# A change to a kernel

A Trainium2 kernel in Tile. Each change is traced through the code before it is run; then its result is given, and at the end why.

## The inputs

From the reference program:

~~~python
D_MODEL = 2048
BATCH = 1
SEQ = 1024
DEPTH = 2
HEAD_DIM = 128
WIDTH_A = D_MODEL // 2
WIDTH_B = D_MODEL // 2
N_HEADS_A = WIDTH_A // HEAD_DIM
N_HEADS_B = WIDTH_B // HEAD_DIM
CHUNK = 128
Q_BLOCK = 128
SSM_WIDTH = D_MODEL // 2
SSM_GROUP = 16
SSM_GROUPS = SSM_WIDTH // SSM_GROUP
SSM_STATE = 64
EPS = 1e-6
DT_MIN = 1e-3
DT_MAX = 1e-1
kernel_name = "hybrid_sgu_stickbreak_s5_adaln"
_drawn_inputs = setup_inputs
def setup_inputs(seed: int = 0) -> dict:
    key = jax.random.key(seed)
    ks = jax.random.split(key, 24)
    n_even = (DEPTH + 1) // 2
    n_odd = DEPTH // 2
    d = D_MODEL
    nrm = jax.random.normal
    w_in_ab_cols = 3 * WIDTH_A + 4 * WIDTH_B
    log_dt = jax.random.uniform(ks[20], (n_odd, SSM_GROUPS), minval=math.log(DT_MIN), maxval=math.log(DT_MAX))
    n_idx = jnp.arange(SSM_STATE, dtype=jnp.float32)
    return {
        "x": nrm(ks[0], (BATCH, SEQ, d)),
        "c": nrm(ks[1], (BATCH, d)),
        "ln_pre_g": 1.0 + 0.02 * nrm(ks[2], (DEPTH, d)),
        "ln_post_g": 1.0 + 0.02 * nrm(ks[3], (DEPTH, d)),
        "w_mod": nrm(ks[4], (DEPTH, d, 3 * d)) * d ** -0.5,
        "b_mod": 0.02 * nrm(ks[5], (DEPTH, 3 * d)),
        "w_in_ab": nrm(ks[6], (n_even, d, w_in_ab_cols)) * d ** -0.5,
        "w_out_ab": nrm(ks[7], (n_even, WIDTH_A + WIDTH_B, d)) * (WIDTH_A + WIDTH_B) ** -0.5,
        "sgu_norm_g": 1.0 + 0.02 * nrm(ks[8], (n_even, WIDTH_A)),
        "sgu_w": nrm(ks[9], (n_even, N_HEADS_A, CHUNK, CHUNK)) * CHUNK ** -0.5,
        "sgu_b": 1.0 + 0.02 * nrm(ks[10], (n_even, N_HEADS_A, CHUNK)),
        "w_in_ssm": nrm(ks[11], (n_odd, d, 2 * SSM_WIDTH)) * d ** -0.5,
        "w_out_ssm": nrm(ks[12], (n_odd, SSM_WIDTH, d)) * SSM_WIDTH ** -0.5,
        "lam_re": -0.5 + 0.01 * nrm(ks[13], (n_odd, SSM_GROUPS, SSM_STATE)),
        "lam_im": math.pi * n_idx + 0.01 * nrm(ks[14], (n_odd, SSM_GROUPS, SSM_STATE)),
        "b_re": nrm(ks[15], (n_odd, SSM_GROUPS, SSM_STATE, SSM_GROUP)) * (2 * SSM_GROUP) ** -0.5,
        "b_im": nrm(ks[16], (n_odd, SSM_GROUPS, SSM_STATE, SSM_GROUP)) * (2 * SSM_GROUP) ** -0.5,
        "c_re": nrm(ks[17], (n_odd, SSM_GROUPS, SSM_GROUP, SSM_STATE)) * (2 * SSM_STATE) ** -0.5,
        "c_im": nrm(ks[18], (n_odd, SSM_GROUPS, SSM_GROUP, SSM_STATE)) * (2 * SSM_STATE) ** -0.5,
        "d_skip": nrm(ks[19], (n_odd, SSM_WIDTH)),
        "log_dt": log_dt,
        "w_glu": nrm(ks[21], (n_odd, SSM_WIDTH, SSM_WIDTH)) * SSM_WIDTH ** -0.5,
        "b_glu": 0.02 * nrm(ks[22], (n_odd, SSM_WIDTH)),
    }
def setup_inputs(seed=0):
    import zlib
    import numpy as np
    out = dict(_drawn_inputs(seed))
    spreads = {}
    factors = {'ln_pre_g': 2.723,
     'ln_post_g': 3.915,
     'sgu_norm_g': 144.712,
     'sgu_b': 86.394,
     'lam_re': 200.0,
     'b_glu': 8.0,
     'lam_im': 16.772,
     'b_re': 30.496,
     'b_im': 27.74,
     'c_re': 28.632,
     'c_im': 30.802,
     'log_dt': 21.604}
    for name, (base, spread) in spreads.items():
        noise = np.random.default_rng([zlib.crc32(name.encode()), seed]).standard_normal(out[name].shape)
        drawn = base * np.exp(spread * noise) if base else spread * noise
        out[name] = __import__('jax').numpy.asarray(drawn.astype(out[name].dtype))
    for name, factor in factors.items():
        out[name] = (out[name] * factor).astype(out[name].dtype)
    return out
~~~

## The kernel

This version passes the check below. Parts that the changes do not touch are left out, as marked.

~~~python
import math
from contextlib import ExitStack, nullcontext
import concourse.bass as bass
import concourse.tile as tile
from concourse import mybir
from concourse._compat import with_exitstack
from concourse.masks import make_identity
F32 = mybir.dt.float32
F32R = mybir.dt.float32r
BF16 = mybir.dt.bfloat16
AF = mybir.ActivationFunctionType
ALU = mybir.AluOpType
PSUM = bass.MemoryType.PSUM
DRAM = bass.MemoryType.DRAM
D = 2048
L = 1024
KT = 16
HD = 128
EPS = 1e-6
PE = mybir.EngineType.PE
class TableOrder:
    def __init__(self, nc, tc):
        self.nc, self.tc = nc, tc
        self.group = None
        self.last = []
        self.first = None
    def begin(self, group):
        if group == self.group:
            return
        self.group = group
        self.prev = self.last[-8:]
        self.last = []
        self.first = None
        if group == "explog":
            with ExitStack() as st:
                for p in self.prev:
                    st.enter_context(self.tc.issue_after(p))
                r = self.nc.scalar.preload_act_table_set("natural_log_exp_and_others")
            self.first = r.ins
    def act(self, out, in_, func, **kw):
        with ExitStack() as st:
            if self.first is not None:
                st.enter_context(self.tc.issue_after(self.first))
            else:
                for p in self.prev:
                    st.enter_context(self.tc.issue_after(p))
            r = self.nc.scalar.activation(out, in_, func, **kw)
        if self.first is None:
            self.first = r.ins
        self.last.append(r.ins)
        return r
@with_exitstack
def hybrid_trunk(ctx: ExitStack, tc: tile.TileContext, x, c, ln_pre_g, ln_post_g, w_mod, b_mod,
                 w_in_ab, w_out_ab, sgu_norm_g, sgu_w, sgu_b, w_in_ssm, w_out_ssm,
                 lam_re, lam_im, b_re, b_im, c_re, c_im, d_skip, log_dt, w_glu, b_glu, out):
    nc = tc.nc
    V, S, G, T = nc.vector, nc.scalar, nc.gpsimd, nc.tensor
    dma = nc.sync.dma_start
    tab = TableOrder(nc, tc)
    def hi_prio(n=4000):
        return tc.high_priority(offset=min(n, tc.cur_priority))
    def pool(name, bufs=1, **kw):
        return tc.tile_pool(name=name, bufs=bufs, reuse_waits="tile", **kw)
    const = ctx.enter_context(tc.tile_pool(name="const", bufs=1))
    dram = ctx.enter_context(tc.tile_pool(name="dram", bufs=1, space=DRAM))
    wp = ctx.enter_context(tc.tile_pool(name="wp", bufs=3))
# ... lines 67 to 69 left out
    ps_t = ctx.enter_context(tc.tile_pool(name="ps_t", bufs=1, space=PSUM))
    ps_o = ctx.enter_context(tc.tile_pool(name="ps_o", bufs=1, space=PSUM))
# ... lines 72 to 75 left out
    cat_d = dram.tile([16, 128, L], F32, name="cat_d")
    x1_d = dram.tile([8, 128, D], F32, name="x1_d")
    gg_d = dram.tile([3, D], F32, name="gg_d")
    u_d = dram.tile([8, 128, 1024], F32, name="u_d")
    z_d = dram.tile([8, 128, L], F32, name="z_d")
    g_d = dram.tile([8, 128, L], F32, name="g_d")
    wb_d = dram.tile([8, 128, 2048], F32, name="wb_d")
    wc_d = dram.tile([8, 128, 8, 128], F32, name="wc_d")
    kk_d = dram.tile([64, 16, 256], F32, name="kk_d")
    et_d = dram.tile([8, 128, 8, 256], F32, name="et_d")
    ident = const.tile([128, 128], F32, name="ident")
    make_identity(nc, ident)
    ones = const.tile([128, 1], F32, name="ones")
    V.memset(ones, 1.0)
    cols = const.tile([128, 128], F32, name="cols")
    cond = const.tile([128, KT], F32, name="cond")
    asc = const.tile([128, 2, KT], F32, name="asc")
# ... lines 93 to 118 stand in the diff
    SGUG = cols[:, 112:120]
    BGLU = cols[:, 120:128]
    def rstd_from(ss, n, cnt, pool, name):
        r = pool.tile([128, n], F32, tag=name, name=name)
        v = pool.tile([128, n], F32, tag=name + "v", name=name + "v")
        t = pool.tile([128, n], F32, tag=name + "t", name=name + "t")
        V.tensor_scalar(out=v, in0=ss, scalar1=1.0 / cnt, scalar2=EPS, op0=ALU.mult, op1=ALU.add)
        tab.act(r, v, AF.Ln)
        tab.act(r, r, AF.Exp, scale=-0.5)
        V.tensor_tensor(out=t, in0=r, in1=r, op=ALU.mult)
        V.tensor_tensor(out=t, in0=t, in1=v, op=ALU.mult)
# ... lines 130 to 139 stand in the diff
            t = pool.tile([128, n], F32, tag="sct", name="sct")
            V.tensor_tensor(out=t, in0=ps_scale, in1=BSC[layer][:, ks], op=ALU.add)
            V.scalar_tensor_tensor(out=asc[:, layer, ks], in0=t, scalar=1.0, in1=GPRE[layer][:, ks],
                                   op0=ALU.add, op1=ALU.mult)
        if ps_shift is not None:
            V.tensor_tensor(out=shf[:, layer, ks], in0=ps_shift, in1=BSH[layer][:, ks], op=ALU.add)
    def matvec(acc, m, k):
        if k == 0:
            V.tensor_scalar(out=acc, in0=m, scalar1=cond[:, k:k + 1], scalar2=None, op0=ALU.mult)
        else:
            V.scalar_tensor_tensor(out=acc, in0=m, scalar=cond[:, k:k + 1], in1=acc, op0=ALU.mult, op1=ALU.add)
    RAW, SUB = 1024, 512
    def split(h, lo, r, eng=V):
        S.activation(h, r, AF.Copy)
        eng.tensor_tensor(out=lo, in0=r, in1=h, op=ALU.subtract)
    def load_raw(parts, ncols, dma=dma):
        raw = wp.tile([128, RAW], F32, tag="wraw", name="wraw")
        rv = raw.rearrange("p (k n) -> p k n", n=ncols)
        for k, c0, src in parts:
            dma(out=rv[:, k:k + src.shape[1], c0:c0 + src.shape[2]], in_=src)
        return raw
    st = {}
    def load_w(parts, ncols, eng=V, raw=None, dma_=dma):
        if raw is None:
            with hi_prio():
                raw = load_raw(parts, ncols, dma_)
        for i in range(RAW // SUB):
            with hi_prio():
                h = wp.tile([128, SUB], F32R, tag="whi", name="whi")
                lo = wp.tile([128, SUB], F32R, tag="wlo", name="wlo")
                split(h, lo, raw[:, i * SUB:(i + 1) * SUB], eng)
            yield h.rearrange("p (k n) -> p k n", n=ncols), lo.rearrange("p (k n) -> p k n", n=ncols)
    def mm3(ps, sh, sl, mh, ml, first, last):
        T.matmul(ps, sh, mh, start=first, stop=False)
        T.matmul(ps, sh, ml, start=False, stop=False)
        T.matmul(ps, sl, mh, start=False, stop=last)
    def gemm(nk, ncols, src, banks, evac, name, pre=None, eng=V):
        ps = [mm_tile(name) for _ in banks]
        kr, ks = RAW // ncols, SUB // ncols
        k0 = 0
        for ci in range(nk // kr):
            if pre is not None:
                pre(ci)
            for wh, wl in load_w(src(ci * kr, (ci + 1) * kr), ncols, eng):
                if k0 + ks < nk:
                    for kk in range(ks):
                        for b, (wd, f) in enumerate(banks):
                            mm3(ps[b][:, :wd], *f(k0 + kk, wh[:, kk], wl[:, kk]), k0 + kk == 0, False)
                else:
                    for b, (wd, f) in enumerate(banks):
                        for kk in range(ks):
                            mm3(ps[b][:, :wd], *f(k0 + kk, wh[:, kk], wl[:, kk]), k0 + kk == 0, kk == ks - 1)
                        with hi_prio():
                            evac(b, ps[b])
                k0 += ks
# ... lines 195 to 197 left out
    def src_ab(s0, s1, h):
        def src(k0, k1):
            if s1 is None:
                return [(0, 0, w7[:, k0:k1, s0, h * 128:(h + 2) * 128])]
            return [(0, i * 128, w7[:, k0:k1, s, h * 128:(h + 1) * 128]) for i, s in enumerate((s0, s1))]
        return src
    def opT(k, wh, wl, cb, hf):
        cs = slice(cb * 128, (cb + 1) * 128)
        return wh[:, cs], wl[:, cs], hTh[hf][:, k, :], hTl[hf][:, k, :]
    def banks_T(halves):
        return [(512, lambda k, wh, wl, cb=cb, hf=hf: opT(k, wh, wl, cb, hf)) for cb in range(2) for hf in halves]
    def banks_N(hf):
        res = []
        for t in range(4):
            def f(k, wh, wl, t=t):
                s = slice(t * 128, (t + 1) * 128)
                return hTh[hf][:, k, s], hTl[hf][:, k, s], wh, wl
            res.append((256, f))
        return res
    first = ((6, None), (3, 4), (0, 2))
    pq_stack = ctx.enter_context(ExitStack())
    pq = pq_stack.enter_context(pool("pq"))
    pu = pq_stack.enter_context(pool("pu"))
    pv = pq_stack.enter_context(pool("pv"))
    wv0 = w_mod[0].rearrange("(k p) n -> p k n", p=128)
    def perm(t):
        return t.rearrange("p (j n) -> p n j", j=8)
    def new_bz():
        st["bz"] = [pq.tile([128, L], F32, tag=f"bz{i}", name=f"bz{i}") for i in range(2)]
    def new_qk():
        st["q"], st["k"] = (pq.tile([128, L], F32, tag=n, name=n) for n in "qk")
    def new_uz():
        st["u"], st["z"] = (pu.tile([128, L], F32, tag=n, name=n) for n in ("u", "zg"))
    def evac_bz(cb, hf, ps):
        S.activation(perm(st["bz"][cb])[:, hf * 64:(hf + 1) * 64, :], ps.rearrange("p (n j) -> p n j", j=8), AF.Copy)
    def evac_qk(cb, hf, ps):
        S.activation(st["qk"[cb]][:, hf * 512:(hf + 1) * 512], ps, AF.Copy,
                     scale=(1.0 / math.sqrt(HD) if cb == 0 else 1.0))
    def evac_uz(cb, hf, ps):
        S.activation(st["uz"[cb]][:, hf * 512:(hf + 1) * 512], ps, AF.Copy)
    def proj_T(h, s0, s1, ev, name, halves=((0, 1),), eng=V):
        for hs in halves:
            def evac(b, ps, hs=hs):
                cb, hf = divmod(b, len(hs))
                ev(cb, hs[hf], ps)
            gemm(KT, 256, src_ab(s0, s1, h), banks_T(hs), evac, f"{name}{h}e", None, eng)
    def new_v():
        st["av"] = pv.tile([128, 8, 128], F32, tag="av", name="av")
        st["v"] = pv.tile([128, 8, 128], F32, tag="v", name="v", bufs=2)
    def proj_v(h, hf):
        av, v = st["av"], st["v"]
        def evac(b, ps):
            S.activation(av[:, hf * 4 + b, :], ps[:, 0:128], AF.Copy)
# ... lines 251 to 263 stand in the diff
                S.activation(junk, xt[:, t, :], AF.Square, accum_out=ss[:, t:t + 1])
            r = rstd_from(ss, 4, D, p0, f"r{n}")
            for t in range(4):
                if t % 2:
# ... lines 268 to 274 stand in the diff
            for i in range(4):
                T.transpose(pz[:, i * 128:(i + 1) * 128], xt[:, i, cs], ident)
            sc, sh = asc[:, 0, k:k + 1], shf[:, 0, k:k + 1]
            hi = hTh[hf][:, k, :]
            S.activation(hi, pz, AF.Identity, scale=sc, bias=sh)
            full = xt[:, :, cs]
# ... lines 281 to 340 stand in the diff
                last = dma(out=xb[:, t, :], in_=x[0, (4 + t) * 128:(5 + t) * 128, :])
        x_norm(xb, rb[:, 0:2048], 1)
        hTh[1] = big_tile(1, [128, KT, 512], F32R, "hTh1")
        hTl[1] = big_tile(1, [128, KT, 512], F32R, "hTl1")
        new_v()
        proj_v(0, 0)
        xbank = [ps_z.tile([128, 512], F32, tag="z", name="xT") for _ in range(2)]
        with hi_prio():
            for k in range(KT):
                h_tile(1, k, xb, xbank[k % 3] if k % 3 < 2 else ps_t.tile([128, 512], F32, tag="t", name="xT"))
        proj_T(0, *first[0], evac_bz, "bz", ((1,),))
        proj_T(0, *first[1], evac_qk, "qk", ((1,),))
        proj_v(0, 1)
    with pool("pa") as pa, pool("pst") as pst, pool("pat", 2) as pat, ExitStack() as pm_stack:
        pm = pm_stack.enter_context(pool("pm"))
        rows2 = pm.tile([128, 512], F32, tag="mraw", name="rows2", bufs=4)[0:64, 0:128]
        for i in range(2):
            dma(out=rows2[16 * i:16 * i + 16], in_=flat_rows(b_mod[i, 4096:6144], 16))
        dma(out=rows2[32:64], in_=ln_post_g.rearrange("l (r p) -> (l r) p", p=128))
        ps2 = ps_t.tile([128, 64], F32, tag="t", name="cols_ps")
        T.transpose(ps2, rows2, ident[0:64, 0:64])
# ... lines 362 to 367 left out
        def mod_chunk(layer, n0):
            acc = pm.tile([128, 512], F32, tag="macc", name="macc")
            wv = w_mod[layer].rearrange("(k p) n -> p k n", p=128)
            for k in range(KT):
                m = pm.tile([128, 512], F32, tag="mraw", name="mraw", bufs=4)
                dma(out=m, in_=wv[:, k, n0:n0 + 512])
                matvec(acc, m, k)
            part, q = n0 // D, (n0 % D) // 512
            row = part == 2 or (layer == 1 and part == 1)
            if row:
                ps = ps_t.tile([128, 4], F32, tag="t", name="gate_ps")
                col_sums(ps, acc, 4)
                r = layer if part == 2 else 2
                g = gates[:, r * 16 + q * 4:r * 16 + q * 4 + 4]
                ks = slice(q * 4, (q + 1) * 4)
                V.tensor_tensor(out=g, in0=ps, in1=(GATEB if part == 2 else BSC)[layer][:, ks], op=ALU.add)
                V.scalar_tensor_tensor(out=g, in0=g, scalar=0.0 if part == 2 else 1.0,
                                       in1=(GPOST if part == 2 else GPRE)[layer][:, ks], op0=ALU.add, op1=ALU.mult)
            else:
                ps = ps_t.tile([128, 4], F32, tag="t", name="cs")
                col_sums(ps, acc, 4)
                scale_shift(layer, slice(q * 4, (q + 1) * 4), ps if part == 1 else None, ps if part == 0 else None, pm)
        def sgu_scale(h):
            av = st["av"]
            ss = pa.tile([128, 8], F32, tag="ssg", name="ssg")
            jk = pa.tile([128, 128], BF16, tag="sgj", name="sgj")
            for t in range(8):
                S.activation(jk, av[:, t, :], AF.Square, accum_out=ss[:, t:t + 1])
            r = rstd_from(ss, 8, HD, pa, "rsg")
            V.tensor_tensor(out=av, in0=av, in1=r.unsqueeze(2).to_broadcast([128, 8, 128]), op=ALU.mult)
        def sgu_mix(h):
            av = st["av"]
            with hi_prio():
                wr = pa.tile([128, 128], F32, tag="sw", name="sw")
                G.dma_start(out=wr, in_=sgu_w[0, h])
                G.affine_select(out=wr, in_=wr, pattern=[[-1, 128]], base=0, channel_multiplier=1,
                                compare_op=ALU.is_ge, fill=0.0)
                pw = ps_t.tile([128, 128], F32, tag="t", name="sgw")
                T.transpose(pw, wr, ident)
# ... lines 407 to 409 left out
                G.dma_start(out=bb, in_=sgu_b[0, h].partition_broadcast(128))
            s = pa.tile([128, L], F32, tag="sg", name="sg")
            st["s"] = s
            for hf in range(2):
                pz = ps_z.tile([128, 512], F32, tag="z", name="sg_ps")
                for i in range(4):
                    T.matmul(pz[:, i * 128:(i + 1) * 128], av[:, hf * 4 + i, :], wt, start=True, stop=True)
                V.scalar_tensor_tensor(out=s[:, hf * 512:(hf + 1) * 512].rearrange("p (a b) -> p a b", a=4),
                                       in0=pz.rearrange("p (a b) -> p a b", a=4), scalar=SGUG[:, h:h + 1],
                                       in1=bb.unsqueeze(1).to_broadcast([128, 4, 128]), op0=ALU.mult, op1=ALU.add)
        def sgu_out(h):
            u, z, s = st["u"], st["z"], st["s"]
# ... lines 422 to 424 left out
            dma(out=cat_d[h], in_=u)
        def attention(h):
            q, kT, v, bz = st["q"], st["k"], st["v"], st["bz"][h % 2]
            for i in range(8):
                nk = (i + 1) * 128
                units = [(512, nk), (0, 512)] if nk > 512 else [(0, nk)]
                oT = ps_o.tile([128, 128], F32, tag="o", name="oT")
                carry = 0.0
                nb_done = 0
                for (k0, k1) in units:
                    w = k1 - k0
                    diag = k1 == nk
                    z = ps_z.tile([128, 512], F32, tag="z", name="z")
                    T.matmul(z[:, :w], q[:, i * 128:(i + 1) * 128], kT[:, k0:k1], start=True, stop=True)
                    a = pat.tile([128, 512], F32, tag="sp", name="sp")
                    tab.act(a[:, :w], z[:, :w], AF.Abs)
                    tab.act(a[:, :w], a[:, :w], AF.Exp, scale=-1.0)
                    tab.act(a[:, :w], a[:, :w], AF.Ln, bias=1.0)
                    V.scalar_tensor_tensor(out=a[:, :w], in0=z[:, :w], scalar=0.0, in1=a[:, :w], op0=ALU.max, op1=ALU.add)
                    if diag:
                        G.affine_select(out=a[:, w - 128:w], in_=a[:, w - 128:w], pattern=[[-1, 128]], base=0,
                                        channel_multiplier=1, compare_op=ALU.is_gt, fill=0.0)
                    b = pat.tile([128, 512], F32, tag="wt", name="wt")
                    rev = slice(None, None, -1)
                    V.tensor_tensor_scan(out=b[:, :w][:, rev], data0=ones.to_broadcast([128, w]), data1=a[:, :w][:, rev],
# ... lines 450 to 542 left out
    with pool("pb") as pb:
        gg = pb.tile([128, D], F32, name="gg0")
        dma(out=gg, in_=gg_d[0].partition_broadcast(128))
        arow = pb.tile([128, D], F32, name="arow")
        dma(out=arow, in_=gg_d[2].partition_broadcast(128))
# ... lines 548 to 558 left out
        for hf in range(2):
# ... lines 560 to 582 left out
            s1 = pb.tile([128, 4, 4], F32, tag="s1", name="s1", bufs=2)
            for b in range(4):
# ... lines 585 to 599 left out
                rb = rstd_from(sb, 1, D, pb, "rb")
# ... lines 601 to 625 left out
    with pool("pc") as pc:
        def stage(ps, dst, tag="stg"):
# ... lines 628 to 640 left out
        def proj_z(cg, halves, pre=None):
# ... lines 642 to 648 left out
            def evac(b, ps):
                cb, hf = divmod(b, len(halves))
# ... lines 651 to 654 left out
        def s5_block(b):
# ... lines 656 to 660 left out
            for q in range(2):
                wb = pc.tile([128, 4, 2, 128], F32, tag="wb", name="wb", bufs=2)
                dma(out=wb.rearrange("p a b c -> p (a b c)"), in_=wb_d[b][:, q * 1024:(q + 1) * 1024])
                et = pc.tile([128, 4, 2, 128], F32, tag="et", name="et", bufs=2)
# ... lines 665 to 684 left out
            def mul(o, x_, y_):
                V.tensor_tensor(out=o, in0=x_, in1=y_, op=ALU.mult)
            for q in range(2):
                gs_ = slice(q * 4, (q + 1) * 4)
                wb, et = wbs[q], ets[q]
                er, s1 = et[:, :, 0, :], et[:, :, 1, :]
# ... lines 691 to 742 left out
    with pool("pe") as pe:
# ... lines 744 to 755 left out
        for cg in range(4):
            def evac(b, ps, cg=cg):
                cb, hf = divmod(b, 2)
# ... lines 759 to 776 left out
        dma(out=gg, in_=gg_d[1].partition_broadcast(128))
# ... lines 778 to 823 left out
def s5_prep(nc, tc, tab, const, pst, ps_t, ps_o, ident, dma, lam_re, lam_im, b_re, b_im, c_re, c_im,
            d_skip, log_dt, wb_d, wc_d, kk_d, et_d):
    V, S, G, T = nc.vector, nc.scalar, nc.gpsimd, nc.tensor
# ... lines 827 to 829 left out
    def small(shape, name):
        cnt[0] += 1
        return pools[0].tile(shape, F32, tag=f"s5{name}", name=f"s5{name}{cnt[0]}")
    def mul(o, a, b):
        V.tensor_tensor(out=o, in0=a, in1=b, op=ALU.mult)
    def add(o, a, b, op=ALU.add):
        V.tensor_tensor(out=o, in0=a, in1=b, op=op)
    def lin(o, a, m, c0):
        V.tensor_scalar(out=o, in0=a, scalar1=m, scalar2=c0, op0=ALU.mult, op1=ALU.add)
    CRI = small([128, 2, 32], "CRI")
    dcol = small([32, 32], "dcol")
    eye2 = small([32, 16], "eye2")
    t3 = small([128, 32], "t3")
    e8 = small([128, 2, 32], "e8")
# ... lines 844 to 856 left out
    dma(out=lr, in_=lam_re[0].rearrange("(r g) p -> r (g p)", g=2))
    dma(out=li, in_=lam_im[0].rearrange("(r g) p -> r (g p)", g=2))
    dma(out=ldt, in_=log_dt[0].rearrange("(r g) -> r g", g=2))
    dma(out=lr64, in_=lam_re[0])
    dma(out=dt64, in_=log_dt[0].unsqueeze(1))
    dma(out=d32, in_=d_skip[0].rearrange("(r x) -> r x", x=32))
    def g2(t):
        return t.rearrange("r (g p) -> r g p", g=2)
    tab.begin("explog")
    tab.act(ldt, ldt, AF.Exp)
    tab.act(dt64, dt64, AF.Exp)
    dtb = ldt.unsqueeze(2).to_broadcast([32, 2, 64])
    mag, th, tk, sn, cs, qd = (small(N1, n) for n in ("mag", "th", "tk", "sn", "cs", "qd"))
    V.tensor_tensor(out=g2(mag), in0=g2(lr), in1=dtb, op=ALU.mult)
    tab.act(mag, mag, AF.Exp)
    m64 = small([64, 2, 64], "m64")
    V.tensor_scalar(out=lr64, in0=lr64, scalar1=dt64, scalar2=None, op0=ALU.mult)
    for i in range(2):
        tab.act(m64[:, i, :], lr64, AF.Exp)
    V.tensor_tensor(out=g2(th), in0=g2(li), in1=dtb, op=ALU.mult)
    MG = 12582912.0
    V.tensor_scalar(out=tk, in0=th, scalar1=1.0 / (2 * math.pi), scalar2=MG, op0=ALU.mult, op1=ALU.add)
    V.tensor_scalar(out=tk, in0=tk, scalar1=MG, scalar2=None, op0=ALU.subtract)
# ... lines 880 to 883 left out
        V.scalar_tensor_tensor(out=th, in0=tk, scalar=-cc, in1=th, op0=ALU.mult, op1=ALU.add)
    V.tensor_scalar(out=th, in0=th, scalar1=0.25, scalar2=None, op0=ALU.mult)
# ... lines 886 to 888 left out
    for c0 in (1.0 / f(5), -1.0 / f(3)):
        mul(sn, sn, qd)
        V.tensor_scalar(out=sn, in0=sn, scalar1=c0, scalar2=None, op0=ALU.add)
    mul(sn, sn, qd)
    V.scalar_tensor_tensor(out=sn, in0=sn, scalar=1.0, in1=th, op0=ALU.add, op1=ALU.mult)
    lin(cs, qd, -1.0 / f(10), 1.0 / f(8))
    for c0 in (-1.0 / f(6), 1.0 / f(4), -0.5):
        mul(cs, cs, qd)
        V.tensor_scalar(out=cs, in0=cs, scalar1=c0, scalar2=None, op0=ALU.add)
    mul(cs, cs, qd)
    V.tensor_scalar(out=cs, in0=cs, scalar1=1.0, scalar2=None, op0=ALU.add)
    for _ in range(2):
        mul(qd, sn, sn)
        V.scalar_tensor_tensor(out=sn, in0=sn, scalar=2.0, in1=cs, op0=ALU.mult, op1=ALU.mult)
        lin(cs, qd, -2.0, 1.0)
    ar, ai, den, cr, ci, t1 = (small(N1, n) for n in ("ar", "ai", "den", "cr", "ci", "t1"))
    mul(ar, mag, cs)
# ... lines 906 to 909 left out
    V.reciprocal(out=den, in_=den)
    nr = tk
    V.tensor_scalar(out=nr, in0=ar, scalar1=1.0, scalar2=None, op0=ALU.subtract)
# ... lines 913 to 918 left out
    add(ci, ci, t1, ALU.subtract)
    mul(ci, ci, den)
    ptr = ps_t.tile([128, 8, 32], F32, tag="t", name="s5t")
    for i, t in enumerate((ar, ai, cs, sn, cr, ci)):
        T.transpose(ptr[:, i, :], t, ident[0:32, 0:32])
    T.transpose(ptr[:, 6:8, :].rearrange("p a b -> p (a b)"), m64.rearrange("g a p -> g (a p)"), ident[0:64, 0:64])
# ... lines 925 to 927 left out
    ptr = ps_t.tile([32, 32], F32, tag="t", name="s5d")
    T.transpose(ptr, d32, ident[0:32, 0:32])
    V.tensor_copy(dcol, ptr)
# ... lines 931 to 933 left out
    add(eye2, ident[0:32, 0:16], ident[0:32, 16:32])
    for _ in range(3):
        mul(mag8, mag8, mag8)
    def csq(o, a):
        mul(t3, a[0], a[0])
        mul(t4, a[1], a[1])
        V.scalar_tensor_tensor(out=o[1], in0=a[0], scalar=2.0, in1=a[1], op0=ALU.mult, op1=ALU.mult)
        add(o[0], t3, t4, ALU.subtract)
# ... lines 942 to 950 left out
    csq(pair(e8), (ER, EI))
    csq(pair(e8b), pair(e8))
    csq(pair(e8), pair(e8b))
    renorm(pair(e8))
    V.memset(pw[:, 0, 0, :], 1.0)
    V.memset(pw[:, 1, 0, :], 0.0)
    for i in range(8):
        p_, q_ = (pw[:, 0, i, :], pw[:, 1, i, :]), (pw[:, 0, i + 1, :], pw[:, 1, i + 1, :])
        mul(t3, p_[0], AR)
        mul(t4, p_[1], AI)
        add(q_[0], t3, t4, ALU.subtract)
        mul(t3, p_[0], AI)
        mul(t4, p_[1], AR)
        add(q_[1], t3, t4)
    def gm(o, a, b):
        G.tensor_tensor(out=o, in0=a, in1=b, op=ALU.mult)
    def ga(o, a, b, op=ALU.add):
        G.tensor_tensor(out=o, in0=a, in1=b, op=op)
    s5c.close()
    yield mag8
# ... lines 971 to 980 stand in the diff
                for r in range(4):
                    gg = (p0 + r) * 2
                    G.dma_start(out=cl[(ri * 4 + r) * 16:(ri * 4 + r + 1) * 16],
                                in_=src[0, gg:gg + 2].rearrange("g c p -> c g p"))
            pc_ = ps_t.tile([128, 128], F32, tag="t", name="c_ps")
            T.transpose(pc_, cl.rearrange("p a b -> p (a b)"), ident)
            ct = small([128, 2, 4, 16], "cT")
            V.tensor_copy(ct.rearrange("p i a b -> p (i a b)"), pc_)
        Cr, Ci = (ct[:, i, p0 % 4:p0 % 4 + NP, :] for i in range(2))
        NB = [128, NP, 16]
        br, bi = small(NB, "br"), small(NB, "bi")
        G.dma_start(out=br, in_=b_re[0, 2 * p0:2 * (p0 + NP)].rearrange("(r g) p c -> (g p) r c", g=2))
        G.dma_start(out=bi, in_=b_im[0, 2 * p0:2 * (p0 + NP)].rearrange("(r g) p c -> (g p) r c", g=2))
        bbr, bbi = small(NB, "bbr"), bi
        ta = t3.rearrange("p (r c) -> p r c", c=16)
        crb = CR[:, psl].unsqueeze(2).to_broadcast(NB)
        cib = CI[:, psl].unsqueeze(2).to_broadcast(NB)
        mul(bbr, br, crb)
        mul(ta, bi, cib)
        add(bbr, bbr, ta, ALU.subtract)
# ... lines 1001 to 1003 left out
        bd = small([128, 2, NP, 2, 16], "bd")
        V.memset(bd, 0.0)
        for ri, t in enumerate((bbr, bbi)):
            for h in range(2):
                hs = slice(h * 64, (h + 1) * 64)
                V.tensor_copy(bd[hs, ri, :, h, :], t[hs])
        Tr, Ti = small([128, NP, 8, 16], "Tr"), small([128, NP, 8, 16], "Ti")
        tb = small([128, 9, 16], "tb")
        cAr, cAi = small([128, NP, 9, 16], "cAr"), small([128, NP, 9, 16], "cAi")
        for r in range(NP):
            pr_ = pw[:, 0, :, p0 + r].unsqueeze(2)
            pi_ = pw[:, 1, :, p0 + r].unsqueeze(2)
            p8r, p8i = (t[:, 7::-1].to_broadcast([128, 8, 16]) for t in (pr_, pi_))
            vr, vi = (t[:, r, :].unsqueeze(1).to_broadcast([128, 8, 16]) for t in (bbr, bbi))
            gm(Tr[:, r], p8r, vr)
            gm(tb[:, 0:8], p8i, vi)
            ga(Tr[:, r], Tr[:, r], tb[:, 0:8], ALU.subtract)
# ... lines 1021 to 1023 left out
            p9r, p9i = (t.to_broadcast([128, 9, 16]) for t in (pr_, pi_))
            vr, vi = (t[:, r, :].unsqueeze(1).to_broadcast([128, 9, 16]) for t in (Cr, Ci))
            gm(cAr[:, r], p9r, vr)
            gm(tb, p9i, vi)
            ga(cAr[:, r], cAr[:, r], tb, ALU.subtract)
            gm(cAi[:, r], p9r, vi)
            gm(tb, p9i, vr)
            V.scalar_tensor_tensor(out=cAi[:, r], in0=cAi[:, r], scalar=-1.0, in1=tb, op0=ALU.mult, op1=ALU.subtract)
        def write_wb(r):
            wbs = small([128, 2, 2, 2, 64], "wb")
            pt = ps_t.tile([128, 2, 2, 64], F32, tag="t", name="wb_ps")
            for ri, t in enumerate((Tr, Ti)):
                T.transpose(pt[:, ri].rearrange("p a b -> p (a b)"), t[:, r].rearrange("p a b -> p (a b)"), ident)
            for ri in range(2):
                V.tensor_copy(wbs[:, :, 0, ri, :], pt[:, ri])
                S.activation(wbs[:, :, 1, 1 - ri, :], pt[:, ri], AF.Copy, scale=-1.0 if ri == 0 else 1.0)
            dma(out=wb_d[b][:, (g0 + 2 * r) * 256:(g0 + 2 * r + 2) * 256], in_=wbs.rearrange("p a b c d -> p (a b c d)"))
        write_wb(0)
        for ri, t in enumerate((cAr, cAi)):
            for h in range(2):
                dma(out=wc_d[b][ri * 64:(ri + 1) * 64, g0 + h:g0 + 2 * NP:2, :],
                    in_=t[h * 64:(h + 1) * 64, :, 1:9, :].rearrange("p r a c -> p r (a c)"))
        for r in range(NP):
            pk = ps_o.tile([32, 128], F32, tag="o", name="k_ps")
            T.matmul(pk, bd[:, 0, r].rearrange("p a c -> p (a c)"), cAr[:, r, 0:8, :].rearrange("p a c -> p (a c)"),
# ... lines 1049 to 1089 stand in the diff
                    in_=et[h * 64:(h + 1) * 64].rearrange("p r a n -> p r (a n)"))
        yield None
    s5b.close()
_INS = ["x", "c", "ln_pre_g", "ln_post_g", "w_mod", "b_mod", "w_in_ab", "w_out_ab", "sgu_norm_g", "sgu_w", "sgu_b",
        "w_in_ssm", "w_out_ssm", "lam_re", "lam_im", "b_re", "b_im", "c_re", "c_im", "d_skip", "log_dt", "w_glu",
        "b_glu"]
_OUTS = [((1, 1024, 2048), "float32")]
def kernel(**inputs):
    import numpy as _np
    import concourse.bacc as _bacc
    import concourse.tile as _tile
    from concourse import mybir as _mybir
    from concourse.bass_utils import run_bass_kernel_spmd as _run
    nc = _bacc.Bacc("TRN2", target_bir_lowering=False, num_devices=1, dynamic_dma_scratch_size=1024)
    arrays, args = {}, []
    for name in _INS:
        a = _np.ascontiguousarray(inputs[name])
        arrays[f"in_{name}_dram"] = a
        args.append(nc.dram_tensor(f"in_{name}_dram", a.shape, _mybir.dt.from_np(a.dtype), kind="ExternalInput").ap())
    for i, (shape, dtype) in enumerate(_OUTS):
# ... lines 1110 to 1115 left out
~~~

## The check

Each version is built for the chip and then run in the instruction-level simulator with its race detector on. The run must end, and the outputs must be finite and agree with the reference within bounds. A version can fail by a data race, a semaphore race, a deadlock, NaN or inf, wrong values, a read of memory that it has not written, or a refusal by the build. The simulator fills memory that was never written with NaN and refuses most reads of bytes that still belong to an earlier tile. Tile gives a tile its slot at its first write; tiles of one tag take their slots in the order in which the code first writes them, while other ready work may be reordered; a deadlock over slots is found when the kernel is built.

## Change 1, to the kernel above

~~~diff
--- before.py
+++ after.py
@@ -93,26 +93,31 @@
     shf = const.tile([128, 2, KT], F32, name="shf")
     def flat_rows(v, n):
         return v.rearrange("(r p) -> r p", p=128)[0:n]
-    sel = const.tile([128, 1], F32, name="sel")
+    sel = const.tile([128, 2], F32, name="sel")
     V.memset(sel, 0.0)
     for j in range(4):
-        V.memset(sel[32 * j:32 * j + 1], 1.0)
+        V.memset(sel[32 * j:32 * j + 1, j // 2:j // 2 + 1], 1.0)
     xa = big_tile(1, [128, 4, D], F32, "xa")
+    tab.begin("explog")
     with tc.tile_pool(name="p0r", bufs=1) as p0r:
         rows = p0r.tile([128, 128], F32, name="rows")
-        G.dma_start(out=rows[0:16], in_=flat_rows(c[0], 16))
-        G.dma_start(out=rows[16:48], in_=ln_pre_g.rearrange("l (r p) -> (l r) p", p=128))
+        S.dma_start(out=rows[0:16], in_=flat_rows(c[0], 16))
         for i in range(2):
-            G.dma_start(out=rows[48 + 32 * i:80 + 32 * i], in_=flat_rows(b_mod[i, 0:4096], 32))
-        G.dma_start(out=rows[112:120], in_=flat_rows(sgu_norm_g[0], 8))
-        G.dma_start(out=rows[120:128], in_=flat_rows(b_glu[0], 8))
+            S.dma_start(out=rows[48 + 32 * i:80 + 32 * i], in_=flat_rows(b_mod[i, 0:4096], 32))
+        S.dma_start(out=rows[16:48], in_=ln_pre_g.rearrange("l (r p) -> (l r) p", p=128))
+        S.dma_start(out=rows[112:120], in_=flat_rows(sgu_norm_g[0], 8))
+        S.dma_start(out=rows[120:128], in_=flat_rows(b_glu[0], 8))
         for t in range(4):
             dma(out=xa[:, t, :], in_=x[0, t * 128:(t + 1) * 128, :])
         pst = ps_t.tile([128, 128], F32, tag="t", name="cols_ps")
         T.transpose(pst, rows, ident)
         V.tensor_copy(cols, pst)
-    tab.begin("silu")
-    tab.act(cond, cols[:, 0:16], AF.Silu)
+        sig = p0r.tile([128, KT], F32, name="sig")
+        with hi_prio():
+            tab.act(sig, cols[:, 0:16], AF.Exp, scale=-1.0)
+            V.tensor_scalar(out=sig, in0=sig, scalar1=1.0, scalar2=None, op0=ALU.add)
+            V.reciprocal(out=sig, in_=sig)
+            V.tensor_tensor(out=cond, in0=cols[:, 0:16], in1=sig, op=ALU.mult)
     GPRE = (cols[:, 16:32], cols[:, 32:48])
     BSH = (cols[:, 48:64], cols[:, 80:96])
     BSC = (cols[:, 64:80], cols[:, 96:112])
@@ -130,10 +135,10 @@
         V.tensor_scalar(out=t, in0=t, scalar1=-0.5, scalar2=1.5, op0=ALU.mult, op1=ALU.add)
         V.tensor_tensor(out=r, in0=r, in1=t, op=ALU.mult)
         return r
-    def col_sums(ps, acc, n, by=None):
+    def col_sums(ps, acc, n):
         for i in range(n):
           with hi_prio():
-            T.matmul(ps[:, i:i + 1], acc[:, i * 128:(i + 1) * 128], ones if by is None else by, start=True, stop=True)
+            T.matmul(ps[:, i:i + 1], acc[:, i * 128:(i + 1) * 128], ones, start=True, stop=True)
     def scale_shift(layer, ks, ps_scale, ps_shift, pool):
         n = ks.stop - ks.start
         if ps_scale is not None:
@@ -251,13 +256,13 @@
             st["v_done"] = S.activation(v[:, hf * 4 + b, :], ps[:, 128:256], AF.Copy).ins
         gemm(KT, 256, src_ab(1, 5, h), banks_N(hf), evac, f"v{h}e")
     with pool("p0") as p0:
-        tab.begin("explog")
         rb = big_tile(1, [128, 8192], F32, "raw0")
+        ring2 = p0.tile([128, 4, D], F32, tag="xb", name="ring2")
         hTh[0] = big_tile(0, [128, KT, 512], F32R, "hTh0")
         hTl[0] = big_tile(0, [128, KT, 512], F32R, "hTl0")
         condb = pq.tile([128, KT, 32], F32, tag="q", name="condb")
-        V.tensor_copy(condb, cond.unsqueeze(2).to_broadcast([128, KT, 32]))
-        sums = [pu.tile([128, 2, 512], F32, tag=n, name=f"sums_{n}") for n in ("u", "zg")]
+        with hi_prio():
+            V.tensor_copy(condb, cond.unsqueeze(2).to_broadcast([128, KT, 32]))
         def x_norm(xt, junk, n):
             ss = p0.tile([128, 4], F32, tag=f"ss{n}", name=f"ss{n}")
             for t in range(4):
@@ -268,7 +273,6 @@
                     V.tensor_scalar(out=xt[:, t, :], in0=xt[:, t, :], scalar1=r[:, t:t + 1], scalar2=None, op0=ALU.mult)
                 else:
                     S.activation(xt[:, t, :], xt[:, t, :], AF.Copy, scale=r[:, t:t + 1])
-        x_norm(xa, p0.tile([128, 4, D], F32, tag="xb", name="junk0")[:, 0, :], 0)
         ps6 = [mm_tile("first") for _ in range(4)] + [ps_z.tile([128, 512], F32, tag="z", name="first") for _ in range(2)]
         def h_tile(hf, k, xt, pz):
             cs = slice(k * 128, (k + 1) * 128)
@@ -281,60 +285,87 @@
             S.activation(full, pz.rearrange("p (a b) -> p a b", a=4), AF.Identity, scale=sc, bias=sh)
             V.tensor_tensor(out=hTl[hf][:, k, :].rearrange("p (a b) -> p a b", a=4), in0=full,
                             in1=hi.rearrange("p (a b) -> p a b", a=4), op=ALU.subtract)
-        nm = [0]
-        def mod_cols(c0, n):
-            kn = 2048 // n
-            for k0 in range(0, KT, kn):
-                m = rb[:, (nm[0] % 4) * 2048:(nm[0] % 4 + 1) * 2048].rearrange("p (k n) -> p k n", k=kn)
-                nm[0] += 1
-                last = dma(out=m, in_=wv0[:, k0:k0 + kn, c0:c0 + n])
-                yield k0, kn, m, last
-        for kb, (ka, kz) in enumerate(((0, 1), (1, 2), (2, 4), (4, 8), (8, 12), (12, 16))):
-            n = (kz - ka) * 128
-            prow = ps_o.tile([128, 512], F32, tag="o", name="mrow")
-            for k0, kn, m, last in mod_cols(D + ka * 128, n):
-                with hi_prio():
-                    for k in range(k0, k0 + kn):
-                        j = k % 4
-                        T.matmul(prow[32 * j:32 * j + 32, 0:n], condb[:, k, :], m[:, k - k0, :], start=k < 4, stop=k >= 12)
-            srow = sums[1][:, kb % 2, 0:n]
-            with hi_prio():
-                S.activation(srow, prow[:, 0:n], AF.Copy)
-            acc = sums[0][:, kb % 2, 0:n]
-            for k0, kn, m, last in mod_cols(ka * 128, n):
-                for k in range(k0, k0 + kn):
-                    matvec(acc, m[:, k - k0, :], k)
-            pcs = ps_o.tile([128, 8], F32, tag="o", name="cs")
-            col_sums(pcs[:, 0:kz - ka], srow, kz - ka, sel)
-            col_sums(pcs[:, 4:4 + kz - ka], acc, kz - ka)
-            scale_shift(0, slice(ka, kz), pcs[:, 0:kz - ka], pcs[:, 4:4 + kz - ka], p0)
-            with hi_prio():
-                for k in range(ka, kz):
-                    h_tile(0, k, xa, ps_t.tile([128, 512], F32, tag="t", name="xT"))
-            if kb == 0:
-                with hi_prio(), tc.issue_after(last.ins):
-                    raws = [load_raw(src_ab(*first[0], 0)(0, 4), 256)]
-            if kb < 2:
-                continue
-            if kb == 2:
-                with hi_prio(), tc.issue_after(last.ins):
-                    raws += [load_raw(src_ab(*f_, 0)(0, 4), 256) for f_ in first[1:]]
-            for gi, (s0, s1) in enumerate(first):
-                k0 = kz - 4
-                src = src_ab(s0, s1, 0)(k0, k0 + 4)
-                for wh, wl in load_w(src, 256, V, raws[gi] if kb == 2 else None, G.dma_start):
-                    for kk in range(2):
-                        for cb in range(2):
-                            mm3(ps6[gi * 2 + cb], *opT(k0 + kk, wh[:, kk], wl[:, kk], cb, 0), k0 + kk == 0, k0 + kk == KT - 1)
-                    k0 += 2
+        NB = 8
+        chunk, raws, wpair = {}, {}, {}
+        hd = ps_o.tile([128, 512], F32, tag="o", name="mrow")
+        prow = hd[:, 0:256]
+        def load_chunks(b, half):
+            for i in range(2):
+                slot = (4 * b + 2 * half + i + 4) % 8
+                m = rb[:, slot * 2048:(slot + 1) * 2048] if slot < 4 else ring2[:, slot - 4, :]
+                m = m.rearrange("p (k n) -> p k n", k=8)
+                c0 = (i * D) + b * 256
+                st["last"] = dma(out=m, in_=wv0[:, half * 8:half * 8 + 8, c0:c0 + 256])
+                chunk[b, half, i] = m
+        def sums(b, half):
+            for k in range(0, 8, 2):
+                for j in range(4):
+                    m = chunk[b, half, 1 - j // 2]
+                    kk = half * 8 + k + j % 2
+                    T.matmul(prow[32 * j:32 * j + 32], condb[:, kk, :], m[:, k + j % 2, :],
+                             start=kk < 2, stop=kk >= KT - 2)
+        def load_raws(b):
+            for gi, f_ in enumerate(first):
+                raws[gi] = load_raw(src_ab(*f_, 0)(2 * b, 2 * b + 4), 256, G.dma_start)
+        def split_w(b, gi):
+            h = wp.tile([128, SUB], F32R, tag="whi", name="whi")
+            lo = wp.tile([128, SUB], F32R, tag="wlo", name="wlo")
+            split(h, lo, raws[gi][:, (b % 2) * SUB:(b % 2 + 1) * SUB])
+            wpair[gi] = [t.rearrange("p (k n) -> p k n", n=256) for t in (h, lo)]
+        def first_mm(b, kk, gi, w):
+            k = 2 * b + kk
+            for cb in range(2):
+                mm3(ps6[gi * 2 + cb], *opT(k, w[0][:, kk], w[1][:, kk], cb, 0), k == 0, k == KT - 1)
+        def h0(k):
+            h_tile(0, k, xa, ps_t.tile([128, 512], F32, tag="t", name="xT"))
+        load_raws(0)
+        for b in range(2):
+            for half in range(2):
+                load_chunks(b, half)
+        with hi_prio():
+            x_norm(xa, rb[:, 6144:8192], 0)
+        order = {mybir.EngineType.PE, mybir.EngineType.Activation, mybir.EngineType.DVE, mybir.EngineType.SP}
+        with tc.manual_schedule(engines=order), hi_prio():
+            for b in range(NB):
+                old = dict(wpair)
+                sums(b, 0)
+                if b + 2 < NB:
+                    load_chunks(b + 2, 0)
+                if b:
+                    for gi in range(3):
+                        first_mm(b - 1, 0, gi, old[gi])
+                sums(b, 1)
+                if b + 2 < NB:
+                    load_chunks(b + 2, 1)
+                srow = pu.tile([128, 256], F32, tag="u", name="srow")
+                S.activation(srow, prow, AF.Copy)
+                if b:
+                    first_mm(b - 1, 1, 0, old[0])
+                ks = slice(2 * b, 2 * b + 2)
+                cs = hd[:, 256:260].rearrange("p (k s) -> p k s", s=2)
+                for i in range(2):
+                    T.matmul(cs[:, i, :], srow[:, i * 128:(i + 1) * 128], sel, start=True, stop=True)
+                scale_shift(0, ks, cs[:, :, 0], cs[:, :, 1], p0)
+                split_w(b, 0)
+                h0(2 * b)
+                for gi in (1, 2):
+                    if b:
+                        first_mm(b - 1, 1, gi, old[gi])
+                    split_w(b, gi)
+                h0(2 * b + 1)
+                if b % 2 and b + 1 < NB:
+                    load_raws(b + 1)
         new_bz()
         new_qk()
         new_uz()
         evs = (evac_bz, evac_qk, evac_uz)
         for gi in range(3):
-            for cb in range(2):
-                with hi_prio():
+            with hi_prio():
+                for kk in range(2):
+                    first_mm(NB - 1, kk, gi, wpair[gi])
+                for cb in range(2):
                     evs[gi](cb, 0, ps6[gi * 2 + cb])
+        last = st["last"]
         xb = p0.tile([128, 4, D], F32, tag="xb", name="xb")
         for t in range(4):
             with tc.issue_after(last.ins):
@@ -971,10 +1002,58 @@
     NP = 2
     s5b = ExitStack()
     pools[0] = s5b.enter_context(tc.tile_pool(name="s5b", bufs=1, reuse_waits="tile"))
+    def powers(p0):
+        fin, crs = small([128, 2, 4, 16], "fin"), small([128, 2, 4, 8], "crs")
+        em, tp = small([128, 2, 4, 1], "em"), small([128, 4, 8], "tp")
+        V.tensor_copy(em[:, :, :, 0], e8[:, :, p0:p0 + 4])
+        for t, n in ((fin, 16), (crs, 8)):
+            V.memset(t[:, 0, :, 0:1], 1.0)
+            V.memset(t[:, 1, :, 0:1], 0.0)
+            m = 1
+            while m < n:
+                emr, emi = (em[:, i].to_broadcast([128, 4, m]) for i in range(2))
+                o_r, o_i = t[:, 0, :, m:2 * m], t[:, 1, :, m:2 * m]
+                s_r, s_i = t[:, 0, :, 0:m], t[:, 1, :, 0:m]
+                tt = tp[:, :, 0:m]
+                mul(o_r, s_r, emr)
+                mul(tt, s_i, emi)
+                add(o_r, o_r, tt, ALU.subtract)
+                mul(o_i, s_r, emi)
+                mul(tt, s_i, emr)
+                add(o_i, o_i, tt)
+                e_r, e_i = em[:, 0], em[:, 1]
+                x_, y_, w_ = tp[:, :, 0:1], tp[:, :, 1:2], tp[:, :, 2:3]
+                mul(x_, e_r, e_r)
+                mul(y_, e_i, e_i)
+                mul(w_, e_r, e_i)
+                add(e_r, x_, y_, ALU.subtract)
+                add(e_i, w_, w_)
+                m *= 2
+        return fin, crs
+    def cmul(o_r, o_i, fin, crs, tmp):
+        shp = [128, 8, 16]
+        def v3(t):
+            return t.rearrange("p (a b) -> p a b", b=16)
+        for r in range(NP):
+            tt = tmp[:, r]
+            f_r, f_i = (fin[:, i, r].unsqueeze(1).to_broadcast(shp) for i in range(2))
+            c_r, c_i = (crs[:, i, r].unsqueeze(2).to_broadcast(shp) for i in range(2))
+            mul(v3(o_r[:, r]), f_r, c_r)
+            mul(tt, f_i, c_i)
+            add(v3(o_r[:, r]), v3(o_r[:, r]), tt, ALU.subtract)
+            mul(v3(o_i[:, r]), f_r, c_i)
+            mul(tt, f_i, c_r)
+            add(v3(o_i[:, r]), v3(o_i[:, r]), tt)
+    zero = small([128, 2, 64], "cl").rearrange("p a b -> p (a b)")
+    V.memset(zero, 0.0)
+    for i in range(8):
+        dma(out=kk_d[8 * i:8 * i + 8, :, 0:128].rearrange("g c x -> (g c) x"), in_=zero)
     for bq in range(32 // NP):
         p0 = bq * NP
         b, g0 = p0 // 4, (p0 % 4) * 2
         psl = slice(p0, p0 + NP)
+        if p0 % 4 == 0:
+            efin, ecrs = powers(p0)
         if p0 % 4 == 0:
             cl = small([128, 2, 64], "cl")
             for ri, src in enumerate((c_re, c_im)):
@@ -1049,41 +1128,14 @@
                      start=True, stop=False)
             T.matmul(pk, bd[:, 1, r].rearrange("p a c -> p (a c)"), cAi[:, r, 0:8, :].rearrange("p a c -> p (a c)"),
                      start=False, stop=True)
-            kst = small([32, 256], "kst")
-            V.memset(kst[:, 0:128], 0.0)
-            V.tensor_copy(kst[:, 128:256], pk)
-            V.scalar_tensor_tensor(out=kst[:, 128:144], in0=eye2, scalar=dcol[:, p0 + r:p0 + r + 1],
-                                   in1=kst[:, 128:144], op0=ALU.mult, op1=ALU.add)
-            dma(out=kk_d[2 * (p0 + r):2 * (p0 + r) + 2].rearrange("g c x -> (g c) x"), in_=kst)
+            kst = small([32, 128], "kst")
+            V.tensor_copy(kst, pk)
+            V.scalar_tensor_tensor(out=kst[:, 0:16], in0=eye2, scalar=dcol[:, p0 + r:p0 + r + 1],
+                                   in1=kst[:, 0:16], op0=ALU.mult, op1=ALU.add)
+            dma(out=kk_d[2 * (p0 + r):2 * (p0 + r) + 2, :, 128:256].rearrange("g c x -> (g c) x"), in_=kst)
+        write_wb(1)
         et = small([128, NP, 2, 128], "et")
-        em = small([128, 2, NP, 1], "em")
-        tc_ = small([128, NP, 64], "tc")
-        V.memset(et[:, :, 0, 0:1], 1.0)
-        V.memset(et[:, :, 1, 0:1], 0.0)
-        V.tensor_copy(em[:, 0, :, 0], e8[:, 0, psl])
-        V.tensor_copy(em[:, 1, :, 0], e8[:, 1, psl])
-        m = 1
-        while m < 128:
-            emr, emi = (em[:, i].to_broadcast([128, NP, m]) for i in range(2))
-            o_r, o_i = et[:, :, 0, m:2 * m], et[:, :, 1, m:2 * m]
-            s_r, s_i = et[:, :, 0, 0:m], et[:, :, 1, 0:m]
-            tt = tc_[:, :, 0:m]
-            mul(o_r, s_r, emr)
-            mul(tt, s_i, emi)
-            add(o_r, o_r, tt, ALU.subtract)
-            mul(o_i, s_r, emi)
-            mul(tt, s_i, emr)
-            add(o_i, o_i, tt)
-            if 2 * m < 128:
-                e_r, e_i = em[:, 0], em[:, 1]
-                x_, y_, w_ = tc_[:, :, 0:1], tc_[:, :, 1:2], tc_[:, :, 2:3]
-                mul(x_, e_r, e_r)
-                mul(y_, e_i, e_i)
-                mul(w_, e_r, e_i)
-                add(e_r, x_, y_, ALU.subtract)
-                add(e_i, w_, w_)
-            m *= 2
-        write_wb(1)
+        cmul(et[:, :, 0, :], et[:, :, 1, :], efin[:, :, p0 % 4:p0 % 4 + NP], ecrs[:, :, p0 % 4:p0 % 4 + NP], Tr)
         for top in range(2):
             for h in range(2):
                 dma(out=et_d[b][top * 64:(top + 1) * 64, g0 + h:g0 + 2 * NP:2, :],
~~~

### Trace

1. Hunks in order.
 - `sel` becomes [128,2]. The `c`, gain and bias row loads move from `G` to `S` queues. Silu becomes Exp, +1, reciprocal, multiply into `cond`, with a new tile `sig` in `p0r`. `tab.begin("explog")` comes earlier.
 - `col_sums` loses `by`.
 - p0: `ring2` (tag "xb") is new, the `sums` tiles go, `condb` is copied under high priority.
 - The old `x_norm(xa, junk0)` call is removed. The 6-block loop becomes 8 blocks of 256 columns, with bank `hd` (tag "o"), an 8-slot ring over `rb` and `ring2`, `srow` (tag "u"), `manual_schedule`, and a new `x_norm(xa, rb[:, 6144:8192], 0)`.
 - s5: `powers` and `cmul` replace the doubling loop; the zero half of `kk_d` is written once; `kst` is [32,128]; `write_wb(1)` moves up.

2. `sel`. j=0,1 set rows 0 and 32 of column 0; j=2,3 set rows 64 and 96 of column 1. In `sums`, j=0,1 use `chunk[b, half, 1]`, loaded from `c0 = D + b*256` (scale), and j=2,3 use index 0 (shift). So `cs[:, :, 0]` is scale and `cs[:, :, 1]` is shift, matching `scale_shift(0, ks, cs[:, :, 0], cs[:, :, 1], p0)`. The layout agrees.

3. Silu. exp(-c), plus 1, reciprocal, times c gives silu(c). `sig` is written by `tab.act` before each read. The six row loads cover 0-16, 16-48, 48-80, 80-112, 112-120, 120-128: all 128 rows before the transpose.

4. Does the accumulation in `hd` hold? Quadrant j gets kk = j%2, j%2+2, ... up to 14 or 15. `start=kk < 2` fires once per quadrant, on its first matmul; `stop` fires on the last. The `cs` matmuls write all four quadrants with start, clearing the bank's bits, but by then all four groups are finished, and the next block's first matmuls start afresh. `cs` needs `srow`, which ScalarE writes from `prow`, so that read has finished. The next `sums` against VectorE's read of `cs` is a same-bank pair within one tensor, which Tile serializes. No bit or collision fault remains here.

5. `first_mm`. Block b uses weight rows 2b and 2b+1; `raws[gi][:, (b % 2) * SUB:...]` gives rows 0-1 at b=0, rows 2-3 at b=1, and after `load_raws(2)` rows 4-5 at b=2. At block b the pair of b-1 is consumed: kk=0 after `sums(b, 0)`, kk=1 before `split_w(b, gi)`. With 3 slots of whi/wlo, `split_w(b, 0)` needs the pair (b-1,0), whose matmuls both precede it in PE order. At b=7 the last pair is used after the loop, with stop at k=15. `h0(2b)` and `h0(2b+1)` precede their use at b+1. No slot cycle appears in these lines.

6. Ring, slot = (4b + 2·half + i + 4) % 8.
 - b=0: half 0 gives 4, 5; half 1 gives 6, 7 (all in `ring2`).
 - b=1: half 0 gives 8%8=0, 9%8=1; half 1 gives 2, and for i=1: 4+2+1+4 = 11, slot 3.
 - b=2 returns to 4, 5, 6, 7, each half loaded after `sums(b-2, half)` has been traced, so a chunk is not overwritten by its successor before use.
 Slots below 4 lie in `rb[:, slot * 2048:(slot + 1) * 2048]`; slot 3 is `rb[:, 6144:8192]`.

7. Does anything else write those bytes? The text traces `load_chunks` for b=0 and b=1, both halves, and only afterwards `x_norm(xa, rb[:, 6144:8192], 0)`. In it, `S.activation(junk, xt[:, t, :], AF.Square, accum_out=ss[:, t:t + 1])` writes the whole 2048-element junk four times. Those bytes are exactly slot 3, holding `chunk[1, 1, 1]`. Could `hi_prio()` put the junk before the load? Dependencies are taken from trace order: the square is a write after the DMA's write of the same bytes and must wait for it. Priority chooses among ready work only. So the DMA lands first and the squares land over it.

8. Is slot 3 reloaded before its read? The next load into it is `load_chunks(3, 1)`, traced at b=1 after `sums(1, 1)`. `sums(1, 1)` reads `chunk[1, 1, 1]` for j=0 and 1, kk=8..15: it multiplies `condb` by squares of x (t=3 tokens) rather than `w_mod` rows 1024-2047, columns D+256 to D+511. The other half of the sum is correct. The wrong part is about 1024 terms of silu(c)·x², with nonzero mean near 0.2, so on the order of 200, where the true scale is near 1.

9. Consequence. `asc[:, 0, 2:4]` is wrong, so features 256-511 of h are far off for every token, in both `h_tile(0, ...)` and `h_tile(1, ...)`, which read the same `asc`. The layer-0 projections, attention and SGU all use it. All values are finite (squares of normal draws), ordered by Tile's waits, and initialised, so neither a race nor a NaN follows from it.

10. s5. `powers`: `fin` doubles at m=1,2,4,8, squaring `em` four times to e^16; `crs` then builds e^(16a) for a=0..7. `cmul` forms index 16a+b, 128 entries. Its temporary `Tr` is read by `write_wb(1)` beforehand, so that reuse is ordered. `zero` (tag "cl") covers 64 groups in 8 DMAs of 128 rows × 128; `kst` fills columns 128-256. Tile bytes per partition: removed 512 (`tc`) + 1024 (`kst`) + 16 (`em`) = 1552; added 512+256+32+128+512 = 1440. Space does not grow there.

11. Space and slots in p0: `ring2` has the shape and tag of the old junk and `xb`; `xb` follows after the last `sums` read. `srow` is smaller than the other tiles of tag "u". `last = st["last"]` is set before use.

12. Weighing. No build refusal or cycle is visible in the printed lines. Overwriting `chunk[1, 1, 1]` happens on every schedule, and no later load repairs it. The forecast is a finished run with finite, wrong output.

Verdict before the run: it gives wrong values (chance of passing: 4 in 100).

### Result

The version produced NaN or inf.

~~~text
NonfiniteError: dt.float32@wt_2093_set:[[512, 128], [1, 128]]_acted has 4106 nonfinite elements, 25.06103515625%
~~~

## Trying a fix

Steps 7 and 8 name the fault. The inflated scale drives attention scores far past exp's float32 range; where the mask zeroed `a`, nothing offsets a positive score. `wt` is 128 by 128: 4106 of 16384 is 25.06%, about half the 8256 masked places, likely infinities.

~~~diff
--- before.py
+++ after.py
@@ -320,9 +320,9 @@
             h_tile(0, k, xa, ps_t.tile([128, 512], F32, tag="t", name="xT"))
         load_raws(0)
+        with hi_prio():
+            x_norm(xa, rb[:, 6144:8192], 0)
         for b in range(2):
             for half in range(2):
                 load_chunks(b, half)
-        with hi_prio():
-            x_norm(xa, rb[:, 6144:8192], 0)
         order = {mybir.EngineType.PE, mybir.EngineType.Activation, mybir.EngineType.DVE, mybir.EngineType.SP}
         with tc.manual_schedule(engines=order), hi_prio():
~~~

With `x_norm` traced first, the load of `chunk[1, 1, 1]` waits for the four squares and overwrites them, so `sums(1, 1)` reads weights. The normalisation needs only `xa`, whose loads precede the chunk loads, so no cycle appears, and no tile is added. The remaining risk is a second error in the new s5 powers or the manual schedule that the infinities hid; the printed arithmetic there holds, which makes a pass likely. Chance of passing: 87 in 100.

The patched version passed the check.

The run confirms that tracing the squares before the loads clears the message; the patched version was not run on a chip. The patch cures the fault. The slot 3 load now waits for the squares, where in change 1 the squares waited for that load. By the same rule, tracing only `load_chunks(1, 1)` after `x_norm` should also do (not run). The exponential's lines are left out, so its overflow, and the reading that nothing offsets a positive score at the masked places, stay likely and are not shown. The s5 hunks passed, but no run tested them alone.

## Why change 1 failed

The deciding rule is that of two writes to the same bytes the one traced last lands last, which comes from Tile's tracking of accesses. Before the change the squares went to a tile of their own, `junk0`, apart from `rb`. A chip would follow the same ordered writes and also compute with squares in place of weights (not run).

The trace in hindsight. Steps 6 to 8 found the overwritten chunk, and their slots and the estimate of 200 hold on recount. Step 9 went wrong: "All values are finite (squares of normal draws)", and so no NaN. It assumed that finite inputs keep every later value finite, and did not carry the number 200 past `asc`. The printed attention code shows the growth: z is q times k, so the scale error enters twice, after `GPRE`, whose source the inputs multiply by 2.723. With z likely in the tens of thousands, an overflow of the left-out exponential was at least as likely as finite wrong values, even if the result is masked afterwards. Step 12's forecast of finite output fell with step 9.

To carry over. When a scratch buffer shares bytes with a load ring, compute which slot it covers and check whether its write is traced between that slot's load and the last read of what was loaded. Once such corruption is found, carry its magnitude through products, running sums and exponentials before choosing wrong values over inf.
